# A change to a kernel

A Trainium2 kernel in Tile for eight cores. Each change is traced through the code before it is run; then its result is given, and at the end why.

## The inputs

From the reference program:

~~~python
D_MODEL = 1024
BATCH = 1
SEQ = 512
DEPTH = 2
RET_HEADS = 4
RET_QK_DIM = D_MODEL // RET_HEADS
RET_V_DIM = 2 * RET_QK_DIM
RET_QK_W = RET_HEADS * RET_QK_DIM
RET_V_W = RET_HEADS * RET_V_DIM
RET_CHUNK = 128
ROPE_BASE = 10000.0
SB_HEADS = 16
SB_DIM = 64
SB_W = SB_HEADS * SB_DIM
SB_BLOCK = 128
D_FF = 4 * D_MODEL
N_MOD = 6
EPS = 1e-6
GN_EPS = 1e-5
IN_SPLITS = (RET_QK_W, RET_QK_W, RET_V_W, RET_V_W, SB_W, SB_W, SB_W, D_MODEL, D_MODEL)
IN_W = sum(IN_SPLITS)
kernel_name = "hybrid_retention_stickbreaking_gated_block"
_drawn_inputs = setup_float32
def setup_float32(seed: int = 0) -> dict:
    key = jax.random.key(0)
    ks = jax.random.split(key, 16)
    f32 = jnp.float32
    def w(k, shape, fan_in):
        return jax.random.normal(k, shape, f32) * (fan_in ** -0.5)
    def gain(k, shape):
        return 1.0 + 0.02 * jax.random.normal(k, shape, f32)
    return {
        "x": jax.random.normal(ks[0], (BATCH, SEQ, D_MODEL), f32),
        "c": jax.random.normal(ks[1], (BATCH, D_MODEL), f32),
        "norm_mix_g": gain(ks[2], (DEPTH, D_MODEL)),
        "w_in": w(ks[3], (DEPTH, D_MODEL, IN_W), D_MODEL),
        "w_ret_out": w(ks[4], (DEPTH, RET_V_W, D_MODEL), RET_V_W),
        "w_sb_out": w(ks[5], (DEPTH, SB_W, D_MODEL), SB_W),
        "w_mix_out": w(ks[6], (DEPTH, D_MODEL, D_MODEL), D_MODEL),
        "norm_mlp_g": gain(ks[7], (DEPTH, D_MODEL)),
        "w_up": w(ks[8], (DEPTH, D_MODEL, D_FF), D_MODEL),
        "w_down": w(ks[9], (DEPTH, D_FF, D_MODEL), D_FF),
        "w_ada": w(ks[10], (DEPTH, D_MODEL, N_MOD * D_MODEL), D_MODEL),
        "b_ada": 0.02 * jax.random.normal(ks[11], (DEPTH, N_MOD * D_MODEL), f32),
        "final_g": gain(ks[12], (D_MODEL,)),
    }
def setup_float32(seed=0):
    import zlib
    import numpy as np
    out = dict(_drawn_inputs(seed))
    spreads = {}
    factors = {'norm_mix_g': 3.283, 'norm_mlp_g': 2.876, 'final_g': 2.878}
    for name, (base, spread) in spreads.items():
        noise = np.random.default_rng([zlib.crc32(name.encode()), seed]).standard_normal(out[name].shape)
        drawn = base * np.exp(spread * noise) if base else spread * noise
        out[name] = __import__('jax').numpy.asarray(drawn.astype(out[name].dtype))
    for name, factor in factors.items():
        out[name] = (out[name] * factor).astype(out[name].dtype)
    return out
def setup_inputs():
    return {k: jnp.asarray(v).astype(jnp.bfloat16) for k, v in setup_float32(0).items()}
~~~

## The kernel

This version passes the check below. Parts that the changes do not touch are left out, as marked.

~~~python
import contextlib
import ml_dtypes
import numpy as np
import concourse.bass as bass
from concourse import mybir
BF = mybir.dt.bfloat16
F32 = mybir.dt.float32
F16 = mybir.dt.float16
AF = mybir.ActivationFunctionType
OP = mybir.AluOpType
G8 = [list(range(8))]
CHIP = ("core_a", "core_b", "hbm")
D, T, L = 1024, 512, 2
HT = 256
EPS, GN_EPS = 1e-6, 1e-5
# ... lines 16 to 25 left out
def _consts():
    i = np.arange(128)
    ident = np.eye(128)
    negtri = np.where(i[:, None] >= i[None, :], -1.0, 0.0)
    negones = -np.ones((128, 128))
# ... lines 31 to 36 left out
    dec = []
# ... lines 38 to 44 left out
def kernel(tc, ins, outs):
# ... lines 46 to 48 left out
    with es:
        es.enter_context(nc.allow_low_precision(reason="bf16 matmul operands"))
        wp = es.enter_context(tc.sbuf_pool(name="wp", bufs=1))
        sb = es.enter_context(tc.sbuf_pool(name="sb", bufs=1))
        ps = es.enter_context(tc.psum_pool(name="ps", bufs=1))
# ... lines 54 to 56 left out
        rope_d = nc.inline_tensor(rope_d, name="rope_tab")
        dec_d = nc.inline_tensor(dec_d, name="dec_tab")
        pid = nc.sync.partition_id()
        vpid = nc.vector.partition_id()
        MM = nc.tensor.matmul
# ... lines 62 to 69 stand in the diff
        class Block:
            def __init__(self, outs, stream="M"):
                self.cm = tc.collective(replica_groups=G8, shared_outs=[o[:] for o in outs], sems=len(outs), stream=stream)
                self.cc = self.cm.__enter__()
                self.i = 0
            def send(self, out_ap, in_ap, **kw):
                s = self.cc.sems[self.i]
                self.i += 1
                inc = self.cc.remote_dma_broadcast_einops(out_ap, in_ap, remote_sem=s, **kw)
                self.cc.wait_inc(s, inc, acquire=[out_ap])
            def close(self):
                self.cm.__exit__(None, None, None)
        AGP = dict(repeat="R p f -> S p R f")
        dma = nc.sync.dma_start
        chain = []
        W = [dict(), dict()]
        ada = [[], []]
        def bulk(out, in_, depth=2):
            i = dma(out=out, in_=in_)
            if len(chain) >= depth:
                tc.add_manual_dep(i.ins, chain[-depth].ins.name, mybir.DependencyInfo(mybir.DependencyClass.Sync, mybir.DependencyReason.DATA), reason="bulk depth")
            chain.append(i)
        def load_ada(l, i, depth=2):
            a = S("ada", [128, 2048], bufs=3, name=f"ada{l}{i}")
            for j in range(2):
                bulk(a[:, j * 1024 : (j + 1) * 1024], ins["w_ada"][l, :, i * 2048 + j * 1024 : i * 2048 + (j + 1) * 1024], depth)
            ada[l].append(a)
        def load_win(l, parts, depth=2):
# ... lines 98 to 100 left out
            lay = {
# ... lines 102 to 107 left out
            for nm in parts:
                tot = sum(n for n, _ in lay[nm])
                w[nm] = wp.tile([128, 8, tot], BF, name=f"w{nm}{l}", tag=f"w{nm}")
# ... lines 111 to 115 left out
        def load_rest(l, parts, depth=2):
            w = W[l]
            for nm in parts:
                if nm == "ret":
                    w["ret"] = wp.tile([128, 8, 2, 128], BF, name=f"wret{l}", tag="wret")
                    for k in range(0, 8, 4):
                        bulk(w["ret"][:, k : k + 4], ins["w_ret_out"][l].rearrange("(r p j) n -> p r j n", p=128, j=2)[:, k : k + 4], depth)
                    continue
                nk, n, src = {"sbo": (8, 128, "w_sb_out"), "mix": (8, 128, "w_mix_out"), "up": (8, 512, "w_up"), "dn": (4, 1024, "w_down")}[nm]
                w[nm] = wp.tile([128, nk, n], BF, name=f"w{nm}{l}", tag=f"w{nm}")
                step = max(1, 1024 // n)
                v = ins[src][l].rearrange("(k p) n -> p k n", p=128)
                for k in range(0, nk, step):
                    bulk(w[nm][:, k : k + step], v[:, k : k + step], depth)
# ... lines 130 to 138 stand in the diff
        bt = S("bt", [128, 128])
        dma(out=bt[0:96, :], in_=ins["b_ada"].rearrange("l (j p) -> (l j) p", p=128))
        dma(out=bt[96:112, :], in_=ins["norm_mix_g"].rearrange("l (j p) -> (l j) p", p=128))
        dma(out=bt[112:128, :], in_=ins["norm_mlp_g"].rearrange("l (j p) -> (l j) p", p=128))
# ... lines 143 to 148 stand in the diff
        load_win(0, ("vg",), 4)
# ... lines 150 to 160 stand in the diff
            return t
        one8, epsx, epsg, one1 = const("one8", 1.0, (8, 128)), const("epsx", EPS), const("epsg", GN_EPS), const("one1", 1.0)
        nc.scalar.preload_act_table_set("natural_log_exp_and_others")
        def sigmoid(out_ap, in_ap, n):
            view = (lambda t: t) if len(in_ap.shape) == 2 else (lambda t: t.rearrange("p (a b) -> p a b", a=2))
# ... lines 166 to 172 stand in the diff
        sigmoid(csg[:], cc1[:], 1)
        cact = S("cact", [128, 1])
        V.tensor_tensor(cact[:], cc1[:], csg[:], op=OP.mult)
        own = [S(f"own{l}", [128, 6], F32) for l in range(L)]
        scs = [S(f"scs{l}", [128, 2], F32) for l in range(L)]
        gnf = S("gnf", [128, 5], F32)
        badaT = S("badaT", [128, 136], F32)
        def mod_part(l, lo, hi):
            n = (hi - lo) * 8
            pm = P("t", f"pm{l}{lo}")
            for i in range(n):
                j = lo * 8 + i
                MM(pm[:, i : i + 1], lhsT=ada[l][j // 16][:, (j % 16) * 128 : (j % 16 + 1) * 128], rhs=cact[:], start=True, stop=True)
            part = S(f"modp{l}{lo}", [128, n], F32)
            V.tensor_copy(part[:], pm[:, 0:n])
            allp = S(f"moda{l}{lo}", [128, 8, n], F32, name=f"moda{l}{lo}")
            bl = Block([allp], "C")
            bl.send(allp[:], part[:], **AGP)
            bl.close()
            return allp
        def mod_full(l, lo, hi, allp):
            n = (hi - lo) * 8
            md = S(f"mod{l}{lo}", [128, n], F32)
            V.reduce_sum(md[:], allp[:].rearrange("p r f -> p f r"), axis=mybir.AxisListType.X)
            V.tensor_add(md[:], md[:], badaT[:, l * 48 + lo * 8 : l * 48 + hi * 8])
            o = own[l]
            V.tensor_copy(o[:, lo:hi], md[:].rearrange("p (m d) -> p m d", d=8)[:, :, bass.ds(vpid, 1)].rearrange("p m a -> p (m a)"))
            if lo == 0:
                V.scalar_tensor_tensor(scs[l][:, 0:1], o[:, 1:2], 1.0, gnf[:, l : l + 1], op0=OP.add, op1=OP.mult)
            if hi == 6:
# ... lines 203 to 241 stand in the diff
                p = P("t", f"pxo{hf}", [128, HT], BF)
                for i in range(2):
                    nc.tensor.transpose(p[:, i * 128 : (i + 1) * 128], xo[:, hf * 2 + i, :], ident)
# ... lines 245 to 268 stand in the diff
            ACT(ln[:], pms[:], AF.Ln, bias=epsx[:], scale=1.0 / D)
            rs = S(f"rs{hf}", [128, 1, HT])
            ACT(rs[:, 0, :], ln[:], AF.Exp, scale=-0.5)
            Hn = S(f"H{hf}", [128, 8, HT], name=f"Hn{hf}")
            for k in range(0, 8, 2):
                V.tensor_tensor(X[:, k : k + 2, :], X[:, k : k + 2, :], rs[:].to_broadcast([128, 2, HT]), op=OP.mult)
                for kk in (k, k + 1):
                    V.tensor_scalar(Hn[:, kk, :], X[:, kk, :], md[:, c0 + kk : c0 + kk + 1], None, op0=OP.add)
            return Hn
# ... lines 278 to 291 stand in the diff
            rot = S(f"rot{hf}", [128, 2, 2, HT], name=f"rot{l}{hf}")
            V.tensor_tensor(m[:, 0], qr[:, :, 0, :], cs, op=OP.mult)
            V.tensor_tensor(m[:, 1], qr[:, :, 1, :], sn, op=OP.mult)
            V.tensor_tensor(rot[:, :, 0, :], m[:, 0], m[:, 1], op=OP.subtract)
            V.tensor_tensor(m[:, 2], qr[:, :, 0, :], sn, op=OP.mult)
# ... lines 297 to 315 stand in the diff
                    for i in range(2):
                        MM(p[:, o : o + n], lhsT=q[:, 1, i, j * 128 : (j + 1) * 128], rhs=q[:, 0, i, t0:256], start=(i == 0), stop=(i == 1))
# ... lines 318 to 339 stand in the diff
                    cols = [0, 256, 512] if i == 0 else [128, 384, 640, 768]
                for j, c in enumerate(cols):
                    MM(p[:, i, :], lhsT=Sc[:, c : c + 128], rhs=st["vg", j // 2][:, j % 2, 0:256], start=(j == 0), stop=(j == tt))
            bst = S(f"bst{hf}", [128, 2, 6], F32)
            for i in range(2):
# ... lines 345 to 351 stand in the diff
            mv = S(f"mv{hf}", [128, 2, 2], F32)
            for i in range(2):
                V.bn_aggr(mv[:, i, :], bsp[:, i].rearrange("p a b -> p (a b)"))
            rg = S(f"rg{hf}", [128, 2], F32)
            ACT(rg[:], mv[:, :, 1], AF.Ln, bias=epsg[:])
            ACT(rg[:], rg[:], AF.Exp, scale=-0.5)
            gt = S(f"gt{hf}", [128, 2, 256])
# ... lines 359 to 364 stand in the diff
                    nc.tensor.transpose(pt[:, j, i, :], gt[:, i, :].rearrange("p (e j) -> p j e", j=2)[:, j, :], ident)
            gT = S(f"gT{hf}", [128, 512])
            V.tensor_copy(gT[:], pt[:].rearrange("p j i t -> p (j i t)"))
            bl.send(G[:], gT[:], **AGP)
        def sb_proj(l, hf):
            w = W[l]
            p = P("a", f"psq{l}{hf}")
            for i in range(2):
                for k in range(8):
                    MM(p[:, i * HT : (i + 1) * HT], lhsT=w["sqk"][:, k, i * 128 : (i + 1) * 128], rhs=H[hf][:, k, :], start=(k == 0), stop=(k == 7))
            sq = S(f"sqT{hf}", [128, HT], name=f"sqT{l}{hf}")
            V.tensor_scalar(sq[:], p[:, 0:HT], 0.125 / 64.0, None, op0=OP.mult)
            sk = S(f"skT{hf}", [128, HT], name=f"skT{l}{hf}")
            ACT(sk[:], p[:, HT:512], AF.Copy)
            p = P("a", f"psv{l}{hf}")
            for i in range(2):
                for k in range(8):
                    MM(p[:, i * 128 : (i + 1) * 128], lhsT=H[hf][:, k, i * 128 : (i + 1) * 128], rhs=w["sv"][:, k, :], start=(k == 0), stop=(k == 7))
# ... lines 383 to 446 stand in the diff
        def gates(l, hf):
            p = P("a", f"pg{l}{hf}")
            for i in range(2):
                for k in range(8):
                    MM(p[:, i * HT : (i + 1) * HT], lhsT=W[l]["ga"][:, k, i * 128 : (i + 1) * 128], rhs=H[hf][:, k, :], start=(k == 0), stop=(k == 7))
            th = S(f"th{hf}", [128, 512], name=f"th{l}{hf}")
            sigmoid(th[:], p[:], 512)
            st["th", hf] = th
        def y_proj(l, hf, bl, SB, G, M):
            w = W[l]
            p = P("a", f"py2{l}{hf}")
            for k in range(8):
                MM(p[:, 0:HT], lhsT=w["sbo"][:, k, :], rhs=SB[:, k, :], start=(k == 0), stop=(k == 7))
            for k in range(8):
                for j in range(2):
                    MM(p[:, HT:512], lhsT=w["ret"][:, k, j, :], rhs=G[:, k, j * HT : (j + 1) * HT], start=(k == 0 and j == 0), stop=(k == 7 and j == 1))
            mm = S(f"mm{hf}", [128, 512], F32)
            V.tensor_tensor(mm[:], st["th", hf][:], p[:], op=OP.mult)
            mg = S(f"mg{hf}", [128, HT])
            V.tensor_tensor(mg[:], mm[:, 0:HT], mm[:, HT:512], op=OP.add)
            bl.send(M[:], mg[:], **AGP)
        def mix(l, hf, M):
            p = P("a", f"pmx{l}{hf}")
            for k in range(8):
                MM(p[:, 0:HT], lhsT=W[l]["mix"][:, k, :], rhs=M[:, k, :], start=(k == 0), stop=(k == 7))
            xn = S(f"x{hf}", [128, HT], F32, bufs=2, name="x2")
# ... lines 473 to 507 stand in the diff
                MM(p[:, 0:HT], lhsT=ident, rhs=rd[:, k, :], start=(k == 0), stop=(k == 7))
            xn = S(f"x{hf}", [128, HT], F32, bufs=2, name="x3")
# ... lines 510 to 640 stand in the diff
                    V.tensor_scalar(yo[:], Yv[:, i], rf[:, i : i + 1], None, op0=OP.mult)
                else:
# ... lines 643 to 650 stand in the diff
~~~

## The check

Each version is built for the chip and then run in the instruction-level simulator with its race detector on. The run must end, and the outputs must be finite and agree with the reference within bounds. A version can fail by a data race, a semaphore race, a deadlock, NaN or inf, wrong values, a read of memory that it has not written, or a refusal by the build. The simulator fills memory that was never written with NaN and refuses most reads of bytes that still belong to an earlier tile. Tile gives a tile its slot at its first write; tiles of one tag take their slots in the order in which the code first writes them, while other ready work may be reordered; a deadlock over slots is found when the kernel is built. The race detector takes semaphore waits and drains, with what follows from them, as order. Queue order serves between TensorE's matmuls and transposes, except in the row-tile case below; on another engine it does not order a compute instruction's write after an earlier compute instruction's read, whatever the distance. It also counts as data races, when nothing orders them, two engines on one PSUM bank and 32-partition quadrant, reads included; two matmuls from different row tiles of one tiling mode into one bank and quadrant; and two Pool instructions in which different Q7 cores both read or both write the same 16 partitions, the cores being counted from each operand's start partition. A wait on an engine's compute instruction covers its earlier compute instructions. Most reads of SBUF or PSUM bytes last written under another tensor's name are refused, padding included.

## Change 1, to the kernel above

~~~diff
--- before.py
+++ after.py
@@ -62,8 +62,8 @@
         ACT = nc.scalar.activation
         V = nc.vector
         def P(tag, name, shape=None, dt=F32):
-            bufs = {"z": 2, "a": 2, "o": 1, "t": 1}[tag]
-            shape = shape or ([128, 2, 512] if tag == "z" else [128, 512])
+            bufs = {"a": 6, "o": 1, "t": 1}[tag]
+            shape = shape or [128, 512]
             return ps.tile(list(shape), dt, tag=tag, bufs=bufs, name=name)
         def S(tag, shape, dt=BF, bufs=1, name=None):
             return sb.tile(list(shape), dt, tag=tag, bufs=bufs, name=name or tag)
@@ -130,9 +130,9 @@
         cc1 = S("cc1", [128, 1])
         dma(out=cc1[:], in_=ins["c"].rearrange("a k -> k a"))
         load_ada(0, 0, 6)
-        xs = S("G0", [128, 4, 1024], name="xs")
-        for i in range(4):
-            bulk(xs[:, i, :], ins["x"][0, i * 128 : (i + 1) * 128, :], 6)
+        xs = [S(f"G{i}", [128, 2, 1024], name=f"xs{i}") for i in range(2)]
+        for i in range(2):
+            bulk(xs[0][:, i, :], ins["x"][0, i * 128 : (i + 1) * 128, :], 6)
         cst = wp.tile([128, 640], BF, name="cst")
         dma(out=cst[:], in_=cst_d[:, :])
         ident, negtri, negones, maskb, ones = [cst[:, i * 128 : (i + 1) * 128] for i in range(5)]
@@ -143,6 +143,8 @@
         ft = S("ft", [8, 128])
         dma(out=ft[:], in_=ins["final_g"].rearrange("(j p) -> j p", p=128))
         load_win(0, ("qk",), 4)
+        for i in range(2):
+            bulk(xs[1][:, i, :], ins["x"][0, 256 + i * 128 : 256 + (i + 1) * 128, :], 4)
         rope = wp.tile([128, 2, 512], BF, name="rope")
         bulk(rope[:].rearrange("p a t -> p (a t)"), rope_d[:, :], 4)
         cosT, sinT = rope[:, 0, :], rope[:, 1, :]
@@ -150,11 +152,13 @@
         dec = wp.tile([128, 1280], BF, name="dec")
         bulk(dec[:], dec_d[bass.ds(pid // 2, 1), :, :].rearrange("a p t -> p (a t)"), 4)
         load_win(0, ("sqk", "sv", "ga"), 4)
+        load_rest(0, ("ret", "sbo"))
         load_ada(0, 1)
         load_ada(0, 2)
         xo = S("xo", [128, 4, 128])
+        load_ada(1, 0)
         bulk(xo[:], ins["x"][0].rearrange("(t p) d -> p t d", p=128)[:, :, bass.ds(pid * 128, 128)])
-        load_rest(0, ("ret", "sbo", "mix", "up", "dn"))
+        load_rest(0, ("mix", "up", "dn"))
         def const(nm, v, shape=(128, 1)):
             t = S(nm, list(shape), F32)
             V.memset(t[:], v)
@@ -166,7 +170,7 @@
             e = view(S("e", [128, 1024], bufs=2, name="sge")[:, 0:n])
             ACT(e, in_ap, AF.Exp, scale=-1.0)
             V.tensor_scalar(e, e, 1e18, None, op0=OP.min)
-            f = view(S("lnz", [128, 1024], F32, bufs=2, name="sgf")[:, 0:n])
+            f = view(S("lnz", [128, 512], F32, bufs=2, name="sgf")[:, 0:n])
             ACT(f, e, AF.Ln, bias=one1[:])
             ACT(out_ap, f, AF.Exp, scale=-1.0)
         csg = S("csg", [128, 1], F32)
@@ -203,39 +207,40 @@
                 V.scalar_tensor_tensor(scs[l][:, 1:2], o[:, 4:5], 1.0, gnf[:, 2 + l : 3 + l], op0=OP.add, op1=OP.mult)
             return md
         allp0 = mod_part(0, 0, 2)
+        xn = [S(f"SB{i}", [128, 2, 1024], name=f"xn{i}") for i in range(2)]
         ss = S("ss", [128, 4], F32)
-        for i in range(4):
-            junk = S("e", [128, 1024], bufs=2, name="junk")
-            ACT(junk[:], xs[:, i, :], AF.Square, accum_out=ss[:, i : i + 1])
         rst = S("rst", [128, 4], F32)
-        ACT(rst[:], ss[:], AF.Ln, bias=epsx[:], scale=1.0 / D)
-        ACT(rst[:], rst[:], AF.Exp, scale=-0.5)
-        xn = S("G1", [128, 4, 1024], name="xn")
-        for i in range(4):
-            V.tensor_scalar(xn[:, i, :], xs[:, i, :], rst[:, i : i + 1], None, op0=OP.mult)
+        H = [S(f"H{hf}", [128, 8, HT], name=f"Hi{hf}") for hf in range(2)]
+        def x_norm(hf):
+            for i in range(2):
+                c = slice(hf * 2 + i, hf * 2 + i + 1)
+                junk = S("e", [128, 1024], bufs=2, name="junk")
+                ACT(junk[:], xs[hf][:, i, :], AF.Square, accum_out=ss[:, c])
+                ACT(rst[:, c], ss[:, c], AF.Ln, bias=epsx[:], scale=1.0 / D)
+                ACT(rst[:, c], rst[:, c], AF.Exp, scale=-0.5)
+                V.tensor_scalar(xn[hf][:, i, :], xs[hf][:, i, :], rst[:, c], None, op0=OP.mult)
+            px = [P("a", f"px{hf}{q}", [128, 4, HT], BF) for q in range(2)]
+            for i in range(2):
+                for k in range(8):
+                    nc.tensor.transpose(px[k // 4][:, k % 4, i * 128 : (i + 1) * 128], xn[hf][:, i, k * 128 : (k + 1) * 128], ident)
+            return px
+        def x_mod(hf, px):
+            for k in range(8):
+                src = px[k // 4][:, k % 4, :]
+                if k % 2 == 0:
+                    V.tensor_scalar(H[hf][:, k, :], src, a0[:, k : k + 1], md0[:, k : k + 1], op0=OP.mult, op1=OP.add)
+                else:
+                    ACT(H[hf][:, k, :], src, AF.Identity, scale=a0[:, k : k + 1], bias=md0[:, k : k + 1])
+        px = x_norm(0)
         pb = P("t", "pb", [128, 136], BF)
         nc.tensor.transpose(pb[:, 0:128], bt[:], ident)
         nc.tensor.transpose(pb[:, 128:136], ft[:], ident[0:8, 0:8])
         V.tensor_copy(badaT[:], pb[:])
         V.tensor_copy(gnf[:, 0:5], badaT[:, 96:136].rearrange("p (m d) -> p m d", d=8)[:, :, bass.ds(vpid, 1)].rearrange("p m a -> p (m a)"))
-        px = []
-        for q in range(2):
-            p = P("z", f"px{q}", [128, 4, 512], BF)
-            for kk in range(4):
-                for i in range(4):
-                    nc.tensor.transpose(p[:, kk, i * 128 : (i + 1) * 128], xn[:, i, (q * 4 + kk) * 128 : (q * 4 + kk + 1) * 128], ident)
-            px.append(p)
         md0 = mod_full(0, 0, 2, allp0)
         a0 = S("a0", [128, 8], F32)
         V.scalar_tensor_tensor(a0[:], md0[:, 8:16], 1.0, badaT[:, 96:104], op0=OP.add, op1=OP.mult)
-        H = [S(f"H{hf}", [128, 8, HT], name=f"Hi{hf}") for hf in range(2)]
-        for hf in range(2):
-            for k in range(8):
-                src = px[k // 4][:, k % 4, hf * HT : (hf + 1) * HT]
-                if k % 2 == 0:
-                    V.tensor_scalar(H[hf][:, k, :], src, a0[:, k : k + 1], md0[:, k : k + 1], op0=OP.mult, op1=OP.add)
-                else:
-                    ACT(H[hf][:, k, :], src, AF.Identity, scale=a0[:, k : k + 1], bias=md0[:, k : k + 1])
+        x_mod(0, px)
         xT = [None, None]
         def own_x():
             for hf in range(2):
@@ -245,24 +250,23 @@
                 xt = S(f"x{hf}", [128, HT], F32, bufs=2, name=f"xT{hf}")
                 V.tensor_copy(xt[:], p[:])
                 xT[hf] = xt
-        def norm_tiles(hf, nm):
-            return S(f"rows{hf}", [8, HT], F32, name=f"rows{nm}{hf}"), S(f"X{hf}", [128, 8, HT], name=f"X{nm}{hf}")
-        def stat_send(bl, x, hf, rows):
+        def stat_sq(x, hf):
             sq = S(f"sq{hf}", [128, HT])
             ACT(sq[:], x[:], AF.Square)
+            st["sqn", hf] = sq
+        def stat_send(bl, hf, rows):
+            sq = st["sqn", hf]
             pr = P("t", f"pr{hf}", [1, HT])
             MM(pr[:], lhsT=ones[:, 0:1], rhs=sq[:], start=True, stop=True)
             row = S(f"row{hf}", [1, HT], F32)
             V.tensor_copy(row[:], pr[:])
             bl.send(rows[:], row[:], repeat="R p f -> S (R p) f")
-        def norm_send(bl, x, hf, tiles, l, which):
-            rows, X = tiles
+        def norm_send(bl, x, hf, X, l, which):
             xa = S(f"xa{hf}", [128, HT])
             V.tensor_scalar(xa[:], x[:], scs[l][:, which : which + 1], None, op0=OP.mult)
             bl.send(X[:], xa[:], **AGP)
-            stat_send(bl, x, hf, rows)
-        def norm_recv(hf, tiles, md, c0):
-            rows, X = tiles
+            stat_sq(x, hf)
+        def norm_recv(hf, rows, X, md, c0):
             pms = P("t", f"pms{hf}", [128, HT])
             MM(pms[:], lhsT=one8[:], rhs=rows[:], start=True, stop=True)
             ln = S(f"ln{hf}", [128, HT], F32)
@@ -278,14 +282,13 @@
         HS = (slice(0, 256), slice(256, 512))
         st = dict()
         def qk_proj(l, hf):
-            p = P("z", f"pqk{l}{hf}")
+            qr = S("qr", [128, 2, 2, HT])
             for which in range(2):
+                p = P("a", f"pqk{l}{hf}{which}")
                 for i in range(2):
                     for k in range(8):
-                        MM(p[:, which, i * HT : (i + 1) * HT], lhsT=W[l]["qk"][:, k, (which * 2 + i) * 128 : (which * 2 + i + 1) * 128], rhs=H[hf][:, k, :], start=(k == 0), stop=(k == 7))
-            qr = S("qr", [128, 2, 2, HT])
-            ACT(qr[:, 0].rearrange("p a b -> p (a b)"), p[:, 0, :], AF.Copy)
-            ACT(qr[:, 1].rearrange("p a b -> p (a b)"), p[:, 1, :], AF.Copy)
+                        MM(p[:, i * HT : (i + 1) * HT], lhsT=W[l]["qk"][:, k, (which * 2 + i) * 128 : (which * 2 + i + 1) * 128], rhs=H[hf][:, k, :], start=(k == 0), stop=(k == 7))
+                ACT(qr[:, which].rearrange("p a b -> p (a b)"), p[:], AF.Copy)
             cs = cosT[:, HS[hf]].rearrange("p (a b) -> p a b", a=1).to_broadcast([128, 2, HT])
             sn = sinT[:, HS[hf]].rearrange("p (a b) -> p a b", a=1).to_broadcast([128, 2, HT])
             m = S("rm", [128, 4, 2, HT])
@@ -297,19 +300,21 @@
             V.tensor_tensor(m[:, 3], qr[:, :, 1, :], cs, op=OP.mult)
             V.tensor_tensor(rot[:, :, 1, :], m[:, 2], m[:, 3], op=OP.add)
             st["rot", hf] = rot
-        def vg_proj(l, hf):
-            vg = S(f"vg{hf}", [128, 2, 512], name=f"vg{l}{hf}")
-            for i in range(2):
-                p = P("a", f"pvg{l}{hf}{i}")
-                for k in range(8):
-                    MM(p[:], lhsT=H[hf][:, k, i * 128 : (i + 1) * 128], rhs=W[l]["vg"][:, k, :], start=(k == 0), stop=(k == 7))
-                ACT(vg[:, i, :], p[:], AF.Copy)
-            sg = S(f"sg{hf}", [128, 2, 256], name=f"sg{l}{hf}")
-            sigmoid(sg[:], vg[:, :, 256:512], 512)
-            V.tensor_tensor(sg[:], sg[:], vg[:, :, 256:512], op=OP.mult)
-            st["vg", hf], st["sg", hf] = vg, sg
+        def vg_proj(l, hf, i):
+            if i == 0:
+                st["vg", hf] = S(f"vg{hf}", [128, 2, 512], name=f"vg{l}{hf}")
+            vg = st["vg", hf]
+            p = P("a", f"pvg{l}{hf}{i}")
+            for k in range(8):
+                MM(p[:], lhsT=H[hf][:, k, i * 128 : (i + 1) * 128], rhs=W[l]["vg"][:, k, :], start=(k == 0), stop=(k == 7))
+            ACT(vg[:, i, :], p[:], AF.Copy)
+            if i == 1:
+                sg = S(f"sg{hf}", [128, 2, 256], name=f"sg{l}{hf}")
+                sigmoid(sg[:], vg[:, :, 256:512], 512)
+                V.tensor_tensor(sg[:], sg[:], vg[:, :, 256:512], op=OP.mult)
+                st["sg", hf] = sg
         def ret_scores(l, hf):
-            q, qa = st["rot", hf], None
+            q = st["rot", hf]
             if hf == 0:
                 p = P("a", f"pS{l}0")
                 for j, (o, n, t0) in enumerate([(0, 256, 0), (256, 128, 128)]):
@@ -318,22 +323,21 @@
                 Sc = S("ScA", [128, 384], name=f"ScA{l}")
                 V.tensor_tensor(Sc[:], p[:, 0:384], dec[:, 0:384], op=OP.mult)
             else:
-                p = P("z", f"pS{l}1")
-                pf = p[:].rearrange("p a b -> p (a b)")
                 Sc = S("ScB", [128, 896], name=f"ScB{l}")
-                for j, (o, n, t0) in enumerate([(0, 256, 0), (256, 256, 0), (512, 256, 0), (768, 128, 128)]):
-                    kt = st["rot", j // 2]
-                    for i in range(2):
-                        MM(pf[:, o : o + n], lhsT=kt[:, 1, i, (j % 2) * 128 : (j % 2 + 1) * 128], rhs=q[:, 0, i, t0:256], start=(i == 0), stop=(i == 1))
-                for o, n in ((0, 512), (512, 384)):
-                    V.tensor_tensor(Sc[:, o : o + n], pf[:, o : o + n], dec[:, 384 + o : 384 + o + n], op=OP.mult)
+                for c0, part in ((0, [(0, 256, 0, 0), (256, 256, 0, 1)]), (512, [(0, 256, 0, 2), (256, 128, 128, 3)])):
+                    p = P("a", f"pS{l}1{c0}")
+                    for o, n, t0, j in part:
+                        kt = st["rot", j // 2]
+                        for i in range(2):
+                            MM(p[:, o : o + n], lhsT=kt[:, 1, i, (j % 2) * 128 : (j % 2 + 1) * 128], rhs=q[:, 0, i, t0:256], start=(i == 0), stop=(i == 1))
+                    n = 512 if c0 == 0 else 384
+                    V.tensor_tensor(Sc[:, c0 : c0 + n], p[:, 0:n], dec[:, 384 + c0 : 384 + c0 + n], op=OP.mult)
             st["Sc", hf] = Sc
         def ret_out(l, hf, bl, gnt):
             Sc = st["Sc", hf]
             p = P("o", f"po{l}{hf}", [128, 2, 256])
             for i in range(2):
                 tt = hf * 2 + i
-                cols = [i * 128, 256][0:1] if (hf == 0 and i == 0) else None
                 if hf == 0:
                     cols = [0] if i == 0 else [128, 256]
                 else:
@@ -345,7 +349,7 @@
                 V.bn_stats(bst[:, i, :], p[:, i, :])
             bl.send(gnt[:], bst[:].rearrange("p a b -> p (a b)"), **AGP)
             st["po", hf] = p
-        def ret_gate(l, hf, bl, gnt, G):
+        def ret_gate(l, hf, gnt):
             p = st["po", hf]
             bsp = S(f"bsp{hf}", [128, 2, 2, 6], F32)
             V.tensor_copy(bsp[:], gnt[:, bass.ds((vpid // 2) * 2, 2), :].rearrange("p r (t s) -> p t r s", t=2))
@@ -359,6 +363,9 @@
             for i in range(2):
                 V.tensor_scalar(gt[:, i, :], p[:, i, :], mv[:, i, 0:1], rg[:, i : i + 1], op0=OP.subtract, op1=OP.mult)
             V.tensor_tensor(gt[:], gt[:], st["sg", hf][:], op=OP.mult)
+            st["gt", hf] = gt
+        def ret_send(l, hf, bl, G):
+            gt = st["gt", hf]
             pt = P("t", f"pt{l}{hf}", [128, 2, 2, 128], BF)
             for j in range(2):
                 for i in range(2):
@@ -383,64 +390,53 @@
             sv = S(f"sv{hf}", [128, 2, 128], name=f"sv{l}{hf}")
             ACT(sv[:].rearrange("p a b -> p (a b)"), p[:, 0:256], AF.Copy)
             st["sq", hf], st["sk", hf], st["sv", hf] = sq, sk, sv
-        LAY = ([(0, 256, 0), (256, 128, 128)], [(0, 256, 0), (256, 256, 0), (512, 256, 0), (768, 128, 128)])
-        def zmm(pf, hf, hh, j, base, closing, close):
+        LAY = (
+            [[(0, 0, 256, 0), (1, 256, 128, 128)]],
+            [[(0, 0, 256, 0), (1, 256, 256, 0)], [(2, 0, 256, 0), (3, 256, 128, 128)]],
+        )
+        def zmm(p, hf, hh, blk, close):
             hs = slice(hh * 64, (hh + 1) * 64)
-            o, n, t0 = LAY[hf][j]
-            o += base
+            j, o, n, t0 = blk
             diag = j >= 2 * hf
-            MM(pf[:, o : o + n], lhsT=st["sk", j // 2][hs, (j % 2) * 128 : (j % 2 + 1) * 128], rhs=st["sq", hf][hs, t0:256], start=True, stop=(close and not diag))
+            MM(p[:, o : o + n], lhsT=st["sk", j // 2][hs, (j % 2) * 128 : (j % 2 + 1) * 128], rhs=st["sq", hf][hs, t0:256], start=True, stop=(close and not diag))
             if diag:
-                MM(pf[:, o : o + 128], lhsT=ident, rhs=maskb, start=False, stop=close)
-        def sb_z(l, hf, hh=None):
-            nh = 2 if hf == 0 else 1
-            p = P("z", f"z{l}{hf}{hh}")
-            pf = p[:].rearrange("p a b -> p (a b)")
-            for b in range(nh):
-                for j in range(len(LAY[hf])):
-                    zmm(pf, hf, b if hf == 0 else hh, j, b * 512, None, True)
-            if hf == 0:
-                cut = lambda t: t[:, :, 0:384]
-                sh = [128, 2, 384]
-                mk = lambda tag, dt: S(tag, [128, 1024], dt, bufs=2)[:, 0:768].rearrange("p (a b) -> p a b", a=2)
-            else:
-                cut = lambda t: t[:].rearrange("p a b -> p (a b)")[:, 0:896]
-                sh = [128, 896]
-                mk = lambda tag, dt: S(tag, [128, 1024], dt, bufs=2)[:, 0:896]
-            e = mk("e", BF)
-            ACT(e, cut(p), AF.Exp, scale=64.0)
-            V.tensor_scalar(e, e, 1e18, None, op0=OP.min)
-            ln1 = mk("lnz", F32)
-            ACT(ln1, e, AF.Ln, bias=one1[:])
-            sp = S(f"sp{hf}", sh, F16, bufs=1 + hf, name="sp")
-            V.scalar_tensor_tensor(sp[:], ln1, 1.0 / 64.0, cut(p), op0=OP.mult, op1=OP.max)
-            st["sp", hf, hh] = sp
-        def sb_r(l, hf, hh=None):
-            nh = 2 if hf == 0 else 1
-            sp = st["sp", hf, hh]
-            p = P("z", f"r{l}{hf}{hh}")
-            pf = p[:].rearrange("p a b -> p (a b)")
-            lay = LAY[hf]
-            for b in range(nh):
-                spf = sp[:, b, :] if hf == 0 else sp[:]
-                for j, (o, n, t0) in enumerate(lay):
-                    last = j == len(lay) - 1
-                    zmm(pf, hf, b if hf == 0 else hh, j, b * 512, None, False)
-                    MM(pf[:, b * 512 + o : b * 512 + o + n], lhsT=negtri, rhs=spf[:, o : o + n], start=False, stop=last)
-                    for jj in range(j + 1, len(lay)):
-                        oo, nn, tt0 = lay[jj]
-                        MM(pf[:, b * 512 + o + tt0 - t0 : b * 512 + o + n], lhsT=negones, rhs=spf[:, oo : oo + nn], start=False, stop=(jj == len(lay) - 1))
-            A = S(f"A{hf}", [128, 2, 384] if hf == 0 else [128, 896], bufs=1 + hf, name="A")
-            ACT(A[:], p[:, :, 0:384] if hf == 0 else pf[:, 0:896], AF.Exp, scale=64.0)
-            st["A", hf, hh] = A
+                MM(p[:, o : o + 128], lhsT=ident, rhs=maskb, start=False, stop=close)
+        def sb_z(l, hf, hh):
+            for b, bank in reversed(list(enumerate(LAY[hf]))):
+                n = bank[-1][1] + bank[-1][2]
+                p = P("a", f"z{l}{hf}{hh}{b}")
+                for blk in bank:
+                    zmm(p, hf, hh, blk, True)
+                e = S("e", [128, 1024], bufs=2)[:, 0:n]
+                ACT(e, p[:, 0:n], AF.Exp, scale=64.0)
+                V.tensor_scalar(e, e, 1e18, None, op0=OP.min)
+                ln1 = S("lnz", [128, 512], F32, bufs=2, name="ln1")[:, 0:n]
+                ACT(ln1, e, AF.Ln, bias=one1[:])
+                sp = S(f"sp{hf}{b}", [128, n], F16, bufs=2, name="sp")
+                V.scalar_tensor_tensor(sp[:], ln1, 1.0 / 64.0, p[:, 0:n], op0=OP.mult, op1=OP.max)
+                st["sp", hf, hh, b] = sp
+        def sb_r(l, hf, hh):
+            flat = [(b, blk) for b, bank in enumerate(LAY[hf]) for blk in bank]
+            for b, bank in reversed(list(enumerate(LAY[hf]))):
+                n_all = bank[-1][1] + bank[-1][2]
+                p = P("a", f"r{l}{hf}{hh}{b}")
+                for blk in bank:
+                    j, o, n, t0 = blk
+                    zmm(p, hf, hh, blk, False)
+                    later = [f for f in flat if f[1][0] > j]
+                    MM(p[:, o : o + n], lhsT=negtri, rhs=st["sp", hf, hh, b][:, o : o + n], start=False, stop=not later)
+                    for b2, (j2, o2, n2, u0) in reversed(later):
+                        MM(p[:, o + u0 - t0 : o + n], lhsT=negones, rhs=st["sp", hf, hh, b2][:, o2 : o2 + n2], start=False, stop=(j2 == j + 1))
+                A = S(f"A{hf}{b}", [128, n_all], bufs=2, name="A")
+                ACT(A[:], p[:, 0:n_all], AF.Exp, scale=64.0)
+                st["A", hf, hh, b] = A
         def sb_av(l, hf, bl, SB):
             yp = P("a", f"py{l}{hf}")
+            flat = [(b, blk) for b, bank in enumerate(LAY[hf]) for blk in bank]
             for hh in range(2):
                 hs = slice(hh * 64, (hh + 1) * 64)
-                A = st["A", 0, None][:, hh, :] if hf == 0 else st["A", 1, hh][:]
-                lay = LAY[hf]
-                for j, (o, n, t0) in enumerate(lay):
-                    MM(yp[hs, t0:256], lhsT=st["sv", j // 2][:, j % 2, hs], rhs=A[:, o : o + n], start=(j == 0), stop=(j == len(lay) - 1))
+                for b, (j, o, n, t0) in flat:
+                    MM(yp[hs, t0:256], lhsT=st["sv", j // 2][:, j % 2, hs], rhs=st["A", hf, hh, b][:, o : o + n], start=(j == 0), stop=(j == len(flat) - 1))
             ysb = S(f"ysb{hf}", [128, HT], name=f"ysb{l}{hf}")
             V.tensor_copy(ysb[:], yp[:, 0:HT])
             bl.send(SB[:], ysb[:], **AGP)
@@ -473,35 +469,32 @@
             V.scalar_tensor_tensor(xn[:], p[:, 0:HT], own[l][:, 2:3], xT[hf][:], op0=OP.mult, op1=OP.add)
             xT[hf] = xn
         def up(l, hf, H2):
-            p = P("z", f"pu{l}{hf}")
             u = S(f"u{hf}", [128, 4, HT])
             for f2 in range(2):
+                p = P("a", f"pu{l}{hf}{f2}")
                 for f in range(2):
                     c = (f2 * 2 + f) * 128
                     for k in range(8):
-                        MM(p[:, f2, f * HT : (f + 1) * HT], lhsT=W[l]["up"][:, k, c : c + 128], rhs=H2[:, k, :], start=(k == 0), stop=(k == 7))
+                        MM(p[:, f * HT : (f + 1) * HT], lhsT=W[l]["up"][:, k, c : c + 128], rhs=H2[:, k, :], start=(k == 0), stop=(k == 7))
                 r = S("relu", [128, 512], bufs=2)
-                ACT(r[:], p[:, f2, :], AF.Relu)
+                ACT(r[:], p[:], AF.Relu)
                 V.tensor_tensor(u[:, f2 * 2 : f2 * 2 + 2, :].rearrange("p a b -> p (a b)"), r[:], r[:], op=OP.mult)
             st["u", hf] = u
-        def down(l, hf, part):
+        def down(l, hf, bl, rd):
             u = st["u", hf]
-            if part == 0:
-                st["pd", hf] = S(f"H{hf}", [128, 8, HT], name=f"pd{l}{hf}")
-            pd = st["pd", hf]
-            p = P("z", f"pd{l}{hf}{part}")
-            for s2 in range(2):
+            pd = S(f"H{hf}", [128, 8, HT], name=f"pd{l}{hf}")
+            for s2 in range(4):
+                p = P("a", f"pd{l}{hf}{s2}")
                 for s in range(2):
-                    c = part * 4 + s2 * 2 + s
+                    c = s2 * 2 + s
                     for f in range(4):
-                        MM(p[:, s2, s * HT : (s + 1) * HT], lhsT=W[l]["dn"][:, f, c * 128 : (c + 1) * 128], rhs=u[:, f, :], start=(f == 0), stop=(f == 3))
-                dst = pd[:, part * 4 + s2 * 2 : part * 4 + s2 * 2 + 2, :].rearrange("p a b -> p (a b)")
-                if s2 == 0:
-                    ACT(dst, p[:, s2, :], AF.Copy)
+                        MM(p[:, s * HT : (s + 1) * HT], lhsT=W[l]["dn"][:, f, c * 128 : (c + 1) * 128], rhs=u[:, f, :], start=(f == 0), stop=(f == 3))
+                dst = pd[:, s2 * 2 : s2 * 2 + 2, :].rearrange("p a b -> p (a b)")
+                if s2 % 2 == 0:
+                    ACT(dst, p[:], AF.Copy)
                 else:
-                    V.tensor_copy(dst, p[:, s2, :])
-        def down_send(bl, hf, rd):
-            bl.send(rd[:], st["pd", hf][:], rearrange="R p S f -> S p R f")
+                    V.tensor_copy(dst, p[:])
+            bl.send(rd[:], pd[:], rearrange="R p S f -> S p R f")
         def down_sum(l, hf, rd):
             p = P("a", f"psm{l}{hf}")
             for k in range(8):
@@ -510,131 +503,110 @@
             V.scalar_tensor_tensor(xn[:], p[:, 0:HT], own[l][:, 5:6], xT[hf][:], op0=OP.mult, op1=OP.add)
             xT[hf] = xn
         mods = {}
-        tl = None
-        for l in range(L):
-            gnt = [S(f"gnt{hf}", [128, 8, 12], F32, name=f"gnt{l}{hf}") for hf in range(2)]
-            G = [S(f"G{hf}", [128, 8, 512], name=f"G{l}{hf}") for hf in range(2)]
-            SB = [S(f"SB{hf}", [128, 8, HT], name=f"SB{l}{hf}") for hf in range(2)]
-            if l == 0:
-                bl = Block([gnt[0], gnt[1], SB[0], G[0], G[1], SB[1]])
-                for hf in range(2):
-                    qk_proj(l, hf)
-                for hf in range(2):
-                    vg_proj(l, hf)
-                for hf in range(2):
-                    ret_scores(l, hf)
-                    ret_out(l, hf, bl, gnt[hf])
-                    if hf == 0:
-                        sb_proj(l, 0)
-                        ret_gate_first = True
-                        sb_z(l, 0)
-                        sb_proj(l, 1)
-                        sb_r(l, 0)
-                sb_z(l, 1, 0)
-                sb_z(l, 1, 1)
-            else:
-                bl = blk2
-                H[0] = norm_recv(0, tl[0], mods[1], 0)
-                qk_proj(l, 0)
-                vg_proj(l, 0)
-                down_sum(0, 1, rd[1])
-                norm_send(bl, xT[1], 1, tl[1], 1, 0)
-                bl.close()
-                bl = Block([gnt[0], SB[0], G[0], gnt[1], G[1], SB[1]])
-                ret_scores(l, 0)
-                sb_proj(l, 0)
-                ret_out(l, 0, bl, gnt[0])
-                H[1] = norm_recv(1, tl[1], mods[1], 0)
-                sb_z(l, 0)
-                qk_proj(l, 1)
-                sb_r(l, 0)
-                vg_proj(l, 1)
-                sb_av(l, 0, bl, SB[0])
-                ret_gate(l, 0, bl, gnt[0], G[0])
-                ret_scores(l, 1)
-                sb_proj(l, 1)
-                ret_out(l, 1, bl, gnt[1])
-                sb_z(l, 1, 0)
-                sb_z(l, 1, 1)
-            if l == 0:
-                gates(l, 0)
-                sb_av(l, 0, bl, SB[0])
-                sb_r(l, 1, 0)
-                ret_gate(l, 0, bl, gnt[0], G[0])
-                gates(l, 1)
-                ret_gate(l, 1, bl, gnt[1], G[1])
-                sb_r(l, 1, 1)
-            else:
-                gates(l, 0)
-                sb_r(l, 1, 0)
-                ret_gate(l, 1, bl, gnt[1], G[1])
-                gates(l, 1)
-                sb_r(l, 1, 1)
-            sb_av(l, 1, bl, SB[1])
-            bl.close()
-            if l == 0:
-                own_x()
-                md = mod_part(0, 2, 6)
-                mods[0] = mod_full(0, 2, 6, md)
-                for i in range(3):
-                    load_ada(1, i)
-                load_win(1, ("qk", "vg", "sqk", "sv", "ga"))
-            M = [S(f"M{hf}", [128, 8, HT], name=f"M{l}{hf}") for hf in range(2)]
-            tl = [norm_tiles(hf, f"m{l}") for hf in range(2)]
-            bl = Block([M[0], M[1], tl[0][1], tl[0][0], tl[1][1], tl[1][0]])
-            y_proj(l, 0, bl, SB[0], G[0], M[0])
-            y_proj(l, 1, bl, SB[1], G[1], M[1])
-            for hf in range(2):
-                mix(l, hf, M[hf])
-                norm_send(bl, xT[hf], hf, tl[hf], l, 1)
-            bl.close()
-            if l == 0:
-                md = mod_part(1, 0, 6)
-                mods[1] = mod_full(1, 0, 6, md)
-            last = l == L - 1
-            md2, c2 = (mods[0], 8) if l == 0 else (mods[1], 24)
-            rd = [S(f"M{hf}", [128, 8, HT], name=f"rd{l}{hf}") for hf in range(2)]
-            H2 = [None, None]
-            H2[0] = norm_recv(0, tl[0], md2, c2)
-            up(l, 0, H2[0])
-            H2[1] = norm_recv(1, tl[1], md2, c2)
-            if not last:
-                tl = [norm_tiles(hf, f"n{l}") for hf in range(2)]
-                blk2 = bl = Block([rd[0], rd[1], tl[0][1], tl[0][0], tl[1][1], tl[1][0]])
-            else:
-                rows = [S(f"rows{hf}", [8, HT], F32, name=f"rowsf{hf}") for hf in range(2)]
-                Y = [S(f"X{hf}", [128, 8, HT], name=f"Y{hf}") for hf in range(2)]
-                bl = Block([rd[0], rd[1], rows[0], Y[0], rows[1], Y[1]])
-            down(l, 0, 0)
-            down(l, 0, 1)
-            down_send(bl, 0, rd[0])
-            up(l, 1, H2[1])
-            down(l, 1, 0)
-            down(l, 1, 1)
-            down_send(bl, 1, rd[1])
-            if not last:
-                load_rest(1, ("ret", "sbo", "mix", "up", "dn"))
-                down_sum(l, 0, rd[0])
-                norm_send(bl, xT[0], 0, tl[0], 1, 0)
-        def fin_send(hf):
-            down_sum(1, hf, rd[hf])
-            stat_send(bl, xT[hf], hf, rows[hf])
-            y = S(f"xa{hf}", [128, HT], name="yf")
-            V.tensor_scalar(y[:], xT[hf][:], gnf[:, 4:5], None, op0=OP.mult)
-            pt = P("t", f"ptf{hf}", [128, HT], BF)
-            for i in range(2):
-                nc.tensor.transpose(pt[:, i * 128 : (i + 1) * 128], y[:, i * 128 : (i + 1) * 128], ident)
-            yt = S(f"yt{hf}", [128, HT])
-            V.tensor_copy(yt[:], pt[:])
-            bl.send(Y[hf][:], yt[:], **AGP)
+        def xtile(hf, nm):
+            return S(f"rows{hf}", [8, HT], F32, name=f"rows{nm}{hf}"), S(f"X{hf}", [128, 8, HT], name=f"X{nm}{hf}")
+        def gtiles(l, hf):
+            return S(f"gnt{hf}", [128, 8, 12], F32, name=f"gnt{l}{hf}"), S(f"G{hf}", [128, 8, 512], name=f"G{l}{hf}"), S(f"SB{hf}", [128, 8, HT], name=f"SB{l}{hf}")
+        def phase(x, lx, y, ly):
+            nm = f"{lx}{ly}"
+            o1, o2 = [], []
+            fin = x is not None and lx == L - 1
+            if x is not None:
+                M = S(f"M{x}", [128, 8, HT], name=f"M{nm}")
+                r1, X1 = xtile(x, f"a{nm}")
+                o1 += [M, X1, r1]
+            if y is not None:
+                gnt, G, SB = gtiles(ly, y)
+                o1 += [gnt]
+            b1 = Block(o1)
+            if x is not None:
+                y_proj(lx, x, b1, st["SBt", x], st["Gt", x], M)
+            if y is not None:
+                if y == 0 and ly == 0:
+                    pass
+                elif ly == 0:
+                    x_mod(1, st["px1"])
+                else:
+                    H[y] = norm_recv(y, *st["Xt", y], mods[1, 0], 0)
+                qk_proj(ly, y)
+                if y == 0 and ly == 0:
+                    st["px1"] = x_norm(1)
+            if x is not None:
+                if lx == 0 and x == 0:
+                    mods[0] = mod_full(0, 2, 6, st["allp"])
+                mix(lx, x, M)
+                norm_send(b1, xT[x], x, X1, lx, 1)
+            if y is not None:
+                vg_proj(ly, y, 0)
+            if x is not None:
+                stat_send(b1, x, r1)
+            if y is not None:
+                ret_scores(ly, y)
+                vg_proj(ly, y, 1)
+                sb_proj(ly, y)
+                ret_out(ly, y, b1, gnt)
+            b1.close()
+            if x == 0 and lx == 0:
+                mods[1, 0] = mod_full(1, 0, 2, mod_part(1, 0, 2))
+            if x is not None:
+                R = S(f"M{x}", [128, 8, HT], name=f"R{nm}")
+                o2 += [R]
+            if y is not None:
+                o2 += [SB, G]
+            if x is not None:
+                r2, X2 = xtile(x, f"b{nm}")
+                o2 += [r2, X2] if fin else [X2, r2]
+            b2 = Block(o2)
+            if y is not None:
+                sb_z(ly, y, 0)
+                sb_z(ly, y, 1)
+            if x is not None:
+                md = mods[0] if lx == 0 else mods[1, 1]
+                H2 = norm_recv(x, r1, X1, md, 8)
+                up(lx, x, H2)
+            if y is not None:
+                sb_r(ly, y, 0)
+                ret_gate(ly, y, gnt)
+                sb_r(ly, y, 1)
+            if x is not None:
+                down(lx, x, b2, R)
+            if y is not None:
+                sb_av(ly, y, b2, SB)
+                ret_send(ly, y, b2, G)
+                st["SBt", y], st["Gt", y] = SB, G
+            if x is not None:
+                down_sum(lx, x, R)
+                if not fin:
+                    norm_send(b2, xT[x], x, X2, lx + 1, 0)
+                else:
+                    stat_sq(xT[x], x)
+            if y is not None:
+                gates(ly, y)
+            if x is not None:
+                if not fin:
+                    stat_send(b2, x, r2)
+                    st["Xt", x] = (r2, X2)
+                else:
+                    stat_send(b2, x, r2)
+                    y_ = S(f"xa{x}", [128, HT], name="yf")
+                    V.tensor_scalar(y_[:], xT[x][:], gnf[:, 4:5], None, op0=OP.mult)
+                    pt = P("a", f"ptf{x}", [128, HT], BF)
+                    for i in range(2):
+                        nc.tensor.transpose(pt[:, i * 128 : (i + 1) * 128], y_[:, i * 128 : (i + 1) * 128], ident)
+                    yt = S(f"yt{x}", [128, HT])
+                    V.tensor_copy(yt[:], pt[:])
+                    b2.send(X2[:], yt[:], **AGP)
+                    st["fin", x] = (r2, X2)
+            b2.close()
         def fin_recv(hf):
+            rows, Y = st["fin", hf]
             p = P("t", f"pf{hf}", [128, 2])
             for i in range(2):
-                MM(p[:, i : i + 1], lhsT=rows[hf][:, i * 128 : (i + 1) * 128], rhs=one8[:, 0:1], start=True, stop=True)
+                MM(p[:, i : i + 1], lhsT=rows[:, i * 128 : (i + 1) * 128], rhs=one8[:, 0:1], start=True, stop=True)
             rf = S(f"rf{hf}", [128, 2], F32)
             ACT(rf[:], p[:], AF.Ln, bias=epsx[:], scale=1.0 / D)
             ACT(rf[:], rf[:], AF.Exp, scale=-0.5)
-            Yv = Y[hf][:].rearrange("p r (t d) -> p t r d", t=2)
+            Yv = Y[:].rearrange("p r (t d) -> p t r d", t=2)
             for i in range(2):
                 yo = S("e", [128, 8, 128], bufs=2, name=f"yo{hf}{i}")
                 if i == 0:
@@ -643,8 +615,18 @@
                     ACT(yo[:], Yv[:, i], AF.Copy, scale=rf[:, i : i + 1])
                 t0 = hf * HT + i * 128
                 dma(out=out[0, t0 : t0 + 128, :].rearrange("p (r d) -> p r d", r=8), in_=yo[:])
-        fin_send(0)
-        fin_send(1)
-        bl.close()
+        phase(None, "s", 0, 0)
+        own_x()
+        st["allp"] = mod_part(0, 2, 6)
+        for i in (1, 2):
+            load_ada(1, i)
+        load_win(1, ("qk", "vg", "sqk", "sv", "ga"))
+        load_rest(1, ("ret", "sbo", "mix", "up", "dn"))
+        phase(0, 0, 1, 0)
+        md = mod_part(1, 2, 6)
+        mods[1, 1] = mod_full(1, 2, 6, md)
+        phase(1, 0, 0, 1)
+        phase(0, 1, 1, 1)
+        phase(1, 1, None, "e")
         fin_recv(0)
         fin_recv(1)
~~~

### Trace

1. Hunks in diff order.
 - P: tag "z" removed, "a" raised from 2 to 6 slots.
 - `xs` split in two, tags G0 and G1; the second half is loaded after "qk".
 - `load_rest` split; `load_ada(1, 0)` moved ahead of `xo`.
 - "lnz" narrowed to 512 columns.
 - `x_norm` and `x_mod` per half, with xn in SB0 and SB1.
 - `stat_sq` split from `stat_send`; `norm_recv` takes rows and X apart.
 - `qk_proj`, `vg_proj`, `ret_scores`, `sb_z`, `sb_r`, `sb_av`, `up` and `down` use one-bank tiles.
 - `ret_gate` split from `ret_send`.
 - The layer loop becomes `phase(x, lx, y, ly)`, with blocks b1 and b2.
 - Layer-1 weights are requested after phase one.

2. PSUM. `bufs = {"a": 6, "o": 1, "t": 1}[tag]` gives eight slots. The largest "a" tile is [128,512] F32, 2048 bytes. `px` is [128, 4, 256] BF, also 2048 bytes. Each fills one bank, so eight banks are used of eight. No printed call still says P("z").

3. SBUF. "lnz" falls from 2×4096 to 2×2048 bytes. sp was 1536 + 2×1792 = 5120 bytes; now 2×768 + 2×1024 + 2×768 = 5120. A gives the same sum. xs and xn (4 KiB each) fit under the G (8 KiB) and SB (4 KiB) tiles. moda for layer 1 was 1536 bytes and is now 512 + 1024. There is no growth.

4. Does the fourth ada tile block? Tag "ada" has 3 slots: ada00, ada01, ada02, then ada10, requested before `mod_part(0, 0, 2)` reads ada00. ada10's DMA must wait for those matmuls. They need only ada00, `cact` and tag "t". `cact` comes from `cc1`, loaded earlier. `xo` and the mix/up/dn loads wait behind ada10 through `chain[-depth]`, and none of them feeds these matmuls. There is no cycle.

5. The same question arises for layer-1 weights at one buffer per wp tag. They are requested after phase one, while phase two still reads W[0]. wqk1 waits for `qk_proj(0, 1)`, wvg1 for vg, and so on to ga, read by `gates(0, 1)` at the end of phase two. ret and sbo wait for `y_proj(0, 1)` in phase three, mix for `mix(0, 1)`, up and dn for `up` and `down` there. Phase three reads from layer 1 only qk, vg, sqk, sv and ga, which stand earlier in the chain; ret to dn of layer 1 are first read in phase four. ada11 and ada12 stand before them all and wait only for `mod_part(0, 2, 6)`. No wait points back.

6. Block order. b1 lists M, X1, r1, gnt. The sends run `y_proj` (M), `norm_send` (X1), `stat_send` (r1), `ret_out` (gnt). b2 lists R, SB, G, X2, r2; the sends run `down`, `sb_av`, `ret_send`, `norm_send`, `stat_send`. When fin, the list ends r2, X2, and the code sends rows first, then `b2.send(X2[:], yt[:])`. Phase one lists gnt, then SB and G; the last phase lists M, X1, r1, then R, r2, X2. Index `self.i` matches in every phase, and `sems=len(outs)` equals the sends.

7. b2 names X2 and r2 while X1 and r1, one slot per tag, are still to be read by `norm_recv(x, r1, X1, md, 8)`. Can peers write X2 over a live X1, or does the opening of b2 wait on something behind it? X2 takes its slot only after X1's release, that is after `norm_recv`. That call needs r1 and X1, both acquired in b1, plus mods and tag "t" or H{x} slots; nothing in it waits on b2. If the ready signal is held until the slot is free, the sends of R, SB and G are delayed, not cut off. How `tc.collective` times its ready signal is not printed, so this is the least settled place, but no cycle appears in the printed lines. R takes M{x}, whose last reader `mix` stands before `b1.close()`.

8. Long-held banks. `st["px1"]` holds two "a" slots from phase one to `x_mod(1, ...)` in phase two. Its readers need md0, a0 and the free H1 tile, none made by a later "a" tile. Four slots remain, and the reads may be moved forward. `po` holds "o" from `ret_out` to `ret_gate` in the same phase, before the next `ret_out`.

9. Stick-breaking by hand, hf=1. Banks are (j0 at 0, j1 at 256) and (j2 at 0 width 256, j3 at 256 width 128). For `sb_r` bank 0, j=0: `zmm` starts, negtri adds, then negones for j3, j2, j1. j3 has u0=128, so the output is `p[:, 128 : 256]`, 128 wide, and n2=128. j1 comes last with stop. Bank 1, j=3: `later` is empty and negtri stops. Each block's accumulation ends before the next start in that bank, so clearing the bank's bits, as the Trainium skill's PSUM page describes, harms no open sum. All sp tiles are written in `sb_z` first; two slots per tag hold hh 0 and 1. `sb_av` starts with j=0 at full width 256, then adds. hf=0 has widths 256 and 128, n=384, equal to the old extents.

10. Row tiles. `zmm` uses 64 rows at hh*64. Do hh=0 and hh=1 meet in one bank? Each has its own tile, `z{l}{hf}{hh}{b}`, and a slot is reused only after its ACT and DVE readers. In `sb_av`, hh writes different partitions of yp, with 128 rows each. No conflict.

11. Scores. Sc columns for hf=1 are 0, 256, 512, and 512+256=768. `cols` reads 0, 256, 512 and 128, 384, 640, 768, as laid out. rot0, vg0, sk0 and sv0 of layer 0 are read in phase two and rewritten only in phase three.

12. Modulation. `mod_part(1, 0, 2)` uses j 0 to 15, so ada[1][0]; `mod_part(1, 2, 6)` uses j 16 to 47, tiles 1 and 2. `norm_recv` with offset 8 in a tile starting at chunk 2 is chunk 3, as the former 24. scs[1] column 0 is written before b2 of phase two, where `norm_send(b2, xT[x], x, X2, lx + 1, 0)` reads it. scs[0] column 1 and own[0][2] come from `mod_full(0, 2, 6, ...)`, called before `mix`. own[1][2] and [5] come before phase three.

13. Reads before writes. H[1] is written by `x_mod(1, ...)` before `qk_proj(0, 1)`; th by `gates` one phase before `y_proj`; xT by `own_x` before `mix`. x and y are always opposite halves, so H{x} (H2, then pd) never meets H{y}. `st["Xt", y]` is (rows, X), in the order of `norm_recv`. `st["sqn", hf]` does not shadow `st["sq", hf]`.

14. Engines. The new transposes write bf16 at unit step, 128 columns, which the Trainium skill's PSUM page allows. PSUM readers are VectorE and ScalarE only, and VectorE has one PSUM input in each new call. The px tiles read by both engines in turn are each a single tensor, which Tile serialises.

15. Weighing. No certain fault was found. The riskiest new access is the remote write of X2 into the slot of X1; it closes on X1's release after `norm_recv`, in which nothing waits on b2. Next come the early weight requests, closed by step 5. The forecast is a pass, with a slot deadlock as the main remaining risk.

Verdict before the run: it passes the check (chance of passing: 66 in 100).

### Result

The version passed the check.

## Why change 1 passed

A near version read memory that it had not written, or went out of bounds:

~~~text
concourse.bass_interp.WorkerFailure: Worker process crashed during simulation: 1 (exit code 1), 2 (exit code 1), 3 (exit code 1), 4 (exit code 1), 5 (exit code 1), 6 (exit code 1), 7 (exit code 1), 8 (exit code 1)
Worker 1 raised RuntimeError: Attempt to read data for sbuf tensor scs1_201 (id: 39) accessed memory that's uninitialized
(The other workers' errors are in this exception's `raised`, and on stderr.)
~~~

From that version to this one:

~~~diff
--- before.py
+++ after.py
@@ -157,4 +157,5 @@
         load_ada(0, 2)
         xo = S("xo", [128, 4, 128])
+        load_ada(1, 0)
         bulk(xo[:], ins["x"][0].rearrange("(t p) d -> p t d", p=128)[:, :, bass.ds(pid * 128, 128)])
         load_rest(0, ("mix", "up", "dn"))
@@ -527,5 +528,5 @@
                     x_mod(1, st["px1"])
                 else:
-                    H[y] = norm_recv(y, *st["Xt", y], mods[ly], 0)
+                    H[y] = norm_recv(y, *st["Xt", y], mods[1, 0], 0)
                 qk_proj(ly, y)
                 if y == 0 and ly == 0:
@@ -546,4 +547,6 @@
                 ret_out(ly, y, b1, gnt)
             b1.close()
+            if x == 0 and lx == 0:
+                mods[1, 0] = mod_full(1, 0, 2, mod_part(1, 0, 2))
             if x is not None:
                 R = S(f"M{x}", [128, 8, HT], name=f"R{nm}")
@@ -559,6 +562,6 @@
                 sb_z(ly, y, 1)
             if x is not None:
-                md, c2 = (mods[0], 8) if lx == 0 else (mods[1], 24)
-                H2 = norm_recv(x, r1, X1, md, c2)
+                md = mods[0] if lx == 0 else mods[1, 1]
+                H2 = norm_recv(x, r1, X1, md, 8)
                 up(lx, x, H2)
             if y is not None:
@@ -616,11 +619,11 @@
         own_x()
         st["allp"] = mod_part(0, 2, 6)
-        for i in range(3):
+        for i in (1, 2):
             load_ada(1, i)
         load_win(1, ("qk", "vg", "sqk", "sv", "ga"))
         load_rest(1, ("ret", "sbo", "mix", "up", "dn"))
         phase(0, 0, 1, 0)
-        md = mod_part(1, 0, 6)
-        mods[1] = mod_full(1, 0, 6, md)
+        md = mod_part(1, 2, 6)
+        mods[1, 1] = mod_full(1, 2, 6, md)
         phase(1, 0, 0, 1)
         phase(0, 1, 1, 1)
~~~

The easiest place to break was the order between layer 1's modulation and its first use. In `phase(0, 0, 1, 0)` the tail runs `norm_send(b2, xT[x], x, X2, lx + 1, 0)`, which multiplies by `scs[l][:, which : which + 1]`, that is column 0 of `scs[1]`. That column is written only in `mod_full` under `if lo == 0:`.

In this version `mods[1, 0] = mod_full(1, 0, 2, mod_part(1, 0, 2))` stands right after `b1.close()` when x and lx are 0, so the write precedes the read. Of the ada tiles its matmuls need only ada[1][0], which `load_ada(1, 0)` requests early; that tile waits for the slot of ada00, freed by `mod_part(0, 0, 2)`.

The near version called `mod_full(1, 0, 6, md)` after `phase(0, 0, 1, 0)` returned. The read of scs1 then came before any write, and its run reported tensor `scs1_201` as uninitialized. The rule is the checker's: memory must be written before most reads of it. Splitting the part at 2 also keeps the later indices right: a tile that starts at part 2 puts the MLP shift at column 8, as `norm_recv(x, r1, X1, md, 8)` takes it.

On a chip. No chip run of this version is shown, and a pass in the simulator leaves that open.

The trace in hindsight. The forecast was right. Step 12 decided it: it placed the write of `scs[1]` column 0 before the read in b2, the very point where the near version failed. Step 4 supports it by freeing the ada slot.

Two details that hold: step 12, "chunk 3, as the former 24": in the full tile column 24 is chunk 3, which is right; no value fails there. Step 10, "with 128 rows each": the matmuls contract over 128 partitions, and the outputs are 64 partitions each; the contraction count stands.

Step 7 rested on the unprinted timing of the ready signal; the pass settles that no deadlock or race arises there in the simulator, as it does for the weight requests of step 5. Step 15 ranked that slot as the riskiest access and did not name the scs1 read.

To carry over. When a layer loop is recast as phases that send the next layer's normalised input early, check that the next layer's modulation scale is written before that send, not merely before the next layer begins.
